# A change to a kernel

A Trainium2 kernel in raw Bass. Each change is traced through the code before it is run; then its result is given, and at the end why.

## The inputs

From the reference program:

~~~python
D_MODEL = 2048
BATCH = 1
SEQ = 512
DEPTH = 1
DEC_BATCH = 8
DEC_SEQ = 8
PAST_LEN = 4096
PAGE_SIZE = 128
N_META = 16
MIX_WIDTH = D_MODEL
GDN_HEAD_DIM = 128
GDN_HEADS = (MIX_WIDTH // 2) // GDN_HEAD_DIM
GDN_KEY_W = GDN_HEADS * GDN_HEAD_DIM
GDN_VAL_W = GDN_HEADS * GDN_HEAD_DIM
HG_HEAD_DIM = 128
HG_EXPAND = 128
HG_HEADS = (MIX_WIDTH - GDN_VAL_W) // HG_HEAD_DIM
HG_KEY_W = HG_HEADS * HG_EXPAND
HG_VAL_W = HG_HEADS * HG_HEAD_DIM
CONV_W = 4
CHUNK = 64
D_FF = 4 * D_MODEL
EPS = 1e-6
SPLIT_SIZES = (GDN_KEY_W, GDN_KEY_W, GDN_VAL_W, GDN_VAL_W, GDN_HEADS, GDN_HEADS,
               HG_KEY_W, HG_KEY_W, HG_VAL_W, HG_VAL_W)
N_IN = 2 * GDN_KEY_W + 2 * GDN_VAL_W + 2 * GDN_HEADS + 2 * HG_KEY_W + 2 * HG_VAL_W
kernel_name = "hymba_gdn_hgrn2_decoder_step"
_drawn_inputs = setup_inputs
def setup_inputs(seed: int = 0) -> dict:
    key = jax.random.key(seed)
    ks = jax.random.split(key, 20)
    f32 = jnp.float32
    nrm = lambda k, shape, s: jax.random.normal(k, shape, f32) * s
    dt = jnp.exp(jax.random.uniform(ks[9], (DEPTH, GDN_HEADS), f32)
                 * (math.log(0.1) - math.log(0.001)) + math.log(0.001))
    return {
        "x_prompt": nrm(ks[0], (BATCH, SEQ, D_MODEL), 1.0),
        "x_sample": nrm(ks[1], (DEC_BATCH, DEC_SEQ, D_MODEL), 1.0),
        "state_gdn_conv": nrm(ks[2], (DEPTH, DEC_BATCH, CONV_W - 1, 3 * GDN_KEY_W), 1.0),
        "state_gdn": nrm(ks[3], (DEPTH, DEC_BATCH, GDN_HEADS, GDN_HEAD_DIM, GDN_HEAD_DIM), 0.1),
        "state_hgrn": nrm(ks[4], (DEPTH, DEC_BATCH, HG_HEADS, HG_EXPAND, HG_HEAD_DIM), 0.5),
        "meta_tokens": nrm(ks[5], (N_META, D_MODEL), 1.0),
        "norm1_w": 1.0 + nrm(ks[6], (DEPTH, D_MODEL), 0.02),
        "w_in": nrm(ks[7], (DEPTH, D_MODEL, N_IN), D_MODEL ** -0.5),
        "conv_w": nrm(ks[8], (DEPTH, CONV_W, 3 * GDN_KEY_W), 0.5),
        "a_log": jnp.log(jax.random.uniform(ks[10], (DEPTH, GDN_HEADS), f32, 1.0, 16.0)),
        "dt_bias": dt + jnp.log(-jnp.expm1(-dt)),
        "gdn_norm_w": 1.0 + nrm(ks[11], (DEPTH, GDN_HEAD_DIM), 0.02),
        "hgrn_lb": nrm(ks[12], (DEPTH, HG_KEY_W), 0.1),
        "hgrn_norm_w": 1.0 + nrm(ks[13], (DEPTH, HG_HEAD_DIM), 0.02),
        "w_out": nrm(ks[14], (DEPTH, MIX_WIDTH, D_MODEL), MIX_WIDTH ** -0.5),
        "norm2_w": 1.0 + nrm(ks[15], (DEPTH, D_MODEL), 0.02),
        "w_up": nrm(ks[16], (DEPTH, D_MODEL, D_FF), D_MODEL ** -0.5),
        "w_down": nrm(ks[17], (DEPTH, D_FF, D_MODEL), D_FF ** -0.5),
        "final_norm_w": 1.0 + nrm(ks[18], (D_MODEL,), 0.02),
    }
def setup_inputs(seed=0):
    import zlib
    import numpy as np
    out = dict(_drawn_inputs(seed))
    spreads = {}
    factors = {'gdn_norm_w': 6.81, 'hgrn_norm_w': 6.804, 'norm2_w': 3.26, 'final_norm_w': 2.834}
    for name, (base, spread) in spreads.items():
        noise = np.random.default_rng([zlib.crc32(name.encode()), seed]).standard_normal(out[name].shape)
        drawn = base * np.exp(spread * noise) if base else spread * noise
        out[name] = __import__('jax').numpy.asarray(drawn.astype(out[name].dtype))
    for name, factor in factors.items():
        out[name] = (out[name] * factor).astype(out[name].dtype)
    return out
~~~

## The kernel

This version passes the check below. Parts that the changes do not touch are left out, as marked.

~~~python
from contextlib import ExitStack
import concourse.bass as bass
from concourse import mybir
F32 = mybir.dt.float32
F32R = mybir.dt.float32r
U8 = mybir.dt.uint8
ALU = mybir.AluOpType
ACT = mybir.ActivationFunctionType
AX = mybir.AxisListType
P = 128
D = 2048
KT = D // P
SB, ST = 8, 8
NS, NM, NP_ = SB * ST, 16, 512
T0 = NS + NM
N = T0 + NP_
HALF = N // 2
NW = 5
HEADS = 8
# ... lines 20 to 23 left out
TAPS = 4
PRE = TAPS - 1
USEQ = PRE + ST
UP0 = SB * USEQ
UW = UP0 + PRE + NM + NP_
# ... lines 29 to 32 left out
BIG = 1e18
LEVELS = [1, 2, 4, 8, 16, 32, 64]
# ... lines 35 to 43 left out
LAST_UP = MLP_U0 + GU * (GROUPS - 1) + 2 * FG
def w0(c):
# ... lines 46 to 52 stand in the diff
        eng.wait_ge(steps.sem, h * steps.n + i)
    steps.done(eng.tensor_tensor(spare[:, 0:1], spare[:, 1:2], spare[:, 1:2], ALU.add), name)
class Steps:
    def __init__(self, sem, names):
        self.sem, self.names, self.n = sem, list(names), len(names)
        self.next = 0
        assert len(set(self.names)) == self.n
    def done(self, ins, name):
        assert self.names[self.next % self.n] == name, (self.names[self.next % self.n], name)
        self.next += 1
        ins.then_inc(self.sem, 1)
    def wait(self, eng, name, h):
        eng.wait_ge(self.sem, h * self.n + (self.names.index(name) + 1))
def spread(stages, first, last):
    n = len(stages)
    return {s: first + (i * (last - first)) // max(n - 1, 1) for i, s in enumerate(stages)}
INV = [b for b in LEVELS if b > 1]
# ... lines 70 to 77 stand in the diff
START_DVE = ["params", "ssq0"] + [f"x{k}" for k in range(KT)] + ["ssum", "diag", "rstd", "lb0", "lb1", "lb2", "lb3",
             "one_lb", "dt", "clamp", "abs", "soft", "g", "b", "e_arg", "cols"]
# ... lines 80 to 98 left out
def hymba_kernel(nc, io):
    ctx = ExitStack()
    with ctx:
        def sb(name, shape, dt=F32, stack=ctx):
            return stack.enter_context(nc.sbuf_tensor(name, shape, dt))
        def sem(name):
            return ctx.enter_context(nc.semaphore(name))
        xT_dram = nc.dram_tensor("xT_scratch", [D, N], F32, kind="Internal").ap().rearrange("(k p) n -> p k n", p=P)
# ... lines 107 to 120 left out
        gdn_w, hg_w = (vecs[:, 2 * KT + HEADS + i:2 * KT + HEADS + i + 1] for i in range(2))
        eps = sb("eps", [P, 1])
        pool_spare, dve_spare = sb("pool_spare", [1, 4]), sb("dve_spare", [1, 2])
        rstd = sb("rstd", [P, N])
        with ExitStack() as s:
            x_tok = sb("x_tok", [P, NW, D], stack=s)
            xT = sb("xT", [P, KT, N], stack=s)
            conv_rows = sb("conv_rows", [TAPS * 3 * HEADS, P], stack=s)
# ... lines 129 to 161 stand in the diff
            for d in shape:
                n *= d
            v = tmp[:, top[0]:top[0] + n]
            top[0] += n
            assert top[0] <= 12200
            return v if len(shape) == 1 else v.rearrange("p (a b) -> p a b", a=shape[0])
# ... lines 168 to 175 left out
        r0T, r, vn = at(P), at(P), at(P)
        sc = at(2, P)
# ... lines 178 to 182 left out
        kb, vb, keb = (gate_f[:, i * N:i * N + N] for i in range(3))
        vx = gate_f[:, 0:(SB + 1) * P].rearrange("p (a b) -> p a b", a=SB + 1)
# ... lines 185 to 194 stand in the diff
            relu = sb("relu", [P, 2, N], stack=s)
            relu2 = sb("relu2", [P, N], stack=s)
# ... lines 197 to 203 left out
        main = [ctx.enter_context(nc.psum_tensor(f"main{i}", [P, 2, 512], F32)) for i in range(2)]
        mx = ctx.enter_context(nc.psum_tensor("mx", [P, 4, 512], F32))
        mxf = mx[:, :, :].rearrange("p b n -> p (b n)")
        def mains(t):
            return main[t % 2][:, :, 0:HALF]
        s_x = [sem(f"x_loaded{i}") for i in range(4)]
        s_small = sem("small_loaded")
        s_w = [sem(f"weights_loaded{i}") for i in range(RAW)]
        s_hi = sem("weights_hi")
        s_lo = sem("weights_lo")
        s_unit = sem("unit_done")
        s_evac = sem("tile_evacuated")
        s_k_hi = sem("operand_hi")
# ... lines 217 to 222 stand in the diff
        s_gst_out = sem("gdn_state_stored")
        s_gsc_out = sem("gdn_prompt_state_stored")
        s_hst = sem("hgrn_state_loaded")
        s_hst_out = sem("hgrn_state_stored")
        s_hsc_out = sem("hgrn_prompt_state_stored")
        s_gmix = sem("gdn_mix_stored")
        s_hmix = sem("hgrn_mix_stored")
# ... lines 230 to 245 left out
        s_fw = sem("final_w_loaded")
        gpe, gact, gdve, gpool = (Steps(sem("gdn_pe"), GDN_PE), Steps(sem("gdn_act"), GDN_ACT),
# ... lines 248 to 254 stand in the diff
                           Steps(sem("start_dve"), START_DVE))
        w_in = io["w_in"][0].rearrange("(k p) n -> p k n", p=P)
# ... lines 257 to 263 left out
        def _(sp):
            xs, xm, xp = io["x_sample"].rearrange("b t d -> (b t) d"), io["meta_tokens"], io["x_prompt"][0]
            for q in range(4):
                cols = slice(512 * q, 512 * q + 512)
                sp.dma_start(x_tok[0:NS, 0, cols], xs[:, cols]).then_inc(s_x[q], 16)
                sp.dma_start(x_tok[NS:T0, 0, cols], xm[:, cols]).then_inc(s_x[q], 16)
                sp.dma_start(x_tok[:, 1:NW, cols], xp[:, cols].rearrange("(c p) d -> p c d", p=P)).then_inc(s_x[q], 16)
# ... lines 271 to 302 left out
        def _(pool):
            step = [0]
            def built(ins):
                step[0] += 1
                ins.then_inc(s_mask, 1)
                pool.wait_ge(s_mask, step[0])
# ... lines 309 to 312 left out
            pool.dma_start(conv_rows[:, :], cw).then_inc(s_small, 16)
            pool.dma_start(vec_rows[0:KT, :], io["norm1_w"][0].rearrange("(k p) -> k p", p=P)).then_inc(s_small, 16)
            pool.dma_start(vec_rows[KT:2 * KT, :], io["norm2_w"][0].rearrange("(k p) -> k p", p=P)).then_inc(s_small, 16)
            pool.dma_start(vec_rows[2 * KT:2 * KT + HEADS, :],
                           io["hgrn_lb"][0].rearrange("(k p) -> k p", p=P)).then_inc(s_small, 16)
            pool.dma_start(vec_rows[2 * KT + HEADS:2 * KT + HEADS + 1, :], io["gdn_norm_w"]).then_inc(s_small, 16)
            pool.dma_start(vec_rows[2 * KT + HEADS + 1:2 * KT + HEADS + 2, :], io["hgrn_norm_w"]).then_inc(s_small, 16)
            built(pool.memset(ident[:, :], 0.0))
            keep(ident[:, :], [[-1, P]], 0, 1, ALU.not_equal, 1.0)
            built(pool.memset(ones[:, :], 1.0))
# ... lines 323 to 335 stand in the diff
            pool.dma_start(a_exp[HEADS:16, :], io["a_log"].rearrange("a n -> n a")).then_inc(s_small, 16)
            built(pool.memset(one_hot[:, :], 0.0))
            keep(one_hot[:, :], [[-1, 16]], 0, 1, ALU.not_equal, 1.0)
            built(pool.memset(run[:, :], 1.0))
            built(pool.memset(seq(run)[:, :, 0:1], 0.0))
            built(pool.memset(run[:, NS:NS + 1], 0.0))
# ... lines 342 to 352 left out
            for i, b in enumerate(LEVELS):
# ... lines 354 to 357 left out
                for c in range(NW):
# ... lines 359 to 373 stand in the diff
            def state1_of(name, h):
                ap = io[name][0, 0].rearrange("h k v -> k h v")
                return ap[:, h, :] if isinstance(h, int) else ap[:, bass.ds(h, 1), :].rearrange("k h v -> k (h v)")
# ... lines 377 to 387 stand in the diff
                settle(pool, pool_spare[:, 0:2], gset, "in", h)
                pool.dma_start(state[:, :, :], state_of("state_gdn", h)).then_inc(s_gst, 16)
            def hg_in(h):
                pool.wait_ge(s_gst_out, h * 16 + 16)
                settle(pool, pool_spare[:, 2:4], hset, "in", h)
                pool.dma_start(state[:, :, :], state_of("state_hgrn", h)).then_inc(s_hst, 16)
            def gdn_side(h, first):
                gact.wait(pool, "conv_out", h)
                settle(pool, pool_spare[:, 0:2], gset, "hist_out", h)
                pool.dma_start(cols(hist_s, h), hist_out[0:SB * PRE, :, :]).then_inc(s_hist_out, 16)
                pool.dma_start(cols(hist_p, h), hist_out[SB * PRE:, :, :]).then_inc(s_hist_out, 16)
                gdve.wait(pool, "at", h)
                for b in INV:
                    if b == 2:
                        if not first:
                            gpe.wait(pool, "p64", h - 1)
                    else:
                        gpe.wait(pool, f"p{b // 2}", h)
                    i = LEVELS.index(b)
                    gpool.done(pool.tensor_tensor(xl[:, :, :], aT[:, :, :],
                                                  masks[:, i:i + 1, :].to_broadcast([P, NW, P]), ALU.mult), f"x{b}")
                gdve.wait(pool, "sb", h)
                settle(pool, pool_spare[:, 0:2], gset, "sb", h)
                pool.dma_start(state_of("gdn_sample", h), state[:, :, :]).then_inc(s_gst_out, 16)
                gdve.wait(pool, f"sc_{NW - 1}", h)
                settle(pool, pool_spare[:, 0:2], gset, "sc", h)
                pool.dma_start(state1_of("gdn_prompt", h), sc[:, 0, :]).then_inc(s_gsc_out, 16)
                gdve.wait(pool, "y", h)
                settle(pool, pool_spare[:, 0:2], gset, "y", h)
                pool.dma_start(mixed(h, 0), go[:, :]).then_inc(s_gmix, 16)
            def hg_side(h):
                gdve.wait(pool, "y", h)
                pool.wait_ge(s_gmix, h * 16 + 16)
                pool.wait_ge(s_gsc_out, h * 16 + 16)
                settle(pool, pool_spare[:, 2:4], hset, "zero", h)
                hpool.done(pool.memset(ha, 0.0), "zero")
                hdve.wait(pool, "sb", h)
                settle(pool, pool_spare[:, 2:4], hset, "sb", h)
                pool.dma_start(state_of("hgrn_sample", h), state[:, :, :]).then_inc(s_hst_out, 16)
                hdve.wait(pool, f"sc_{NW - 1}", h)
                settle(pool, pool_spare[:, 2:4], hset, "sc", h)
                pool.dma_start(state1_of("hgrn_prompt", h), hsc[:, NW - 1, :]).then_inc(s_hsc_out, 16)
# ... lines 430 to 444 stand in the diff
            pool.wait_ge(s_gst_out, 16 * HEADS)
            pool.wait_ge(s_gsc_out, 16 * HEADS)
            pool.wait_ge(s_hst_out, 16 * HEADS)
            pool.wait_ge(s_hsc_out, 16 * HEADS)
            pool.wait_ge(s_gmix, 16 * HEADS)
            pool.wait_ge(s_hmix, 16 * HEADS)
            for k in range(KT):
                if k >= 4:
                    pool.wait_ge(s_k_lo, KT + k - 3)
                pool.dma_start(mix_in[:, k % 4, :], mix_dram[:, k, :]).then_inc(s_mixin[k % 4], 16)
            pool.dma_start(x1[:, :, :], xT_dram).then_inc(s_xT, 16)
# ... lines 456 to 482 left out
        def prompt(ap):
            return ap[:, T0:N].rearrange("p (c t) -> p c t", c=4)
        def level(ap, b):
            lo = 0 if b < 8 else NS if b == 8 else T0
            return ap[:, lo:N].rearrange("p (n t b) -> p n t b", t=2, b=b)
        def compact(ap, b):
            lo = (0 if b < 8 else NS if b == 8 else T0) // 2
# ... lines 490 to 492 left out
        def bank(i, a, n, rows=P):
            return mx[0:rows, i, a:a + n]
        def wins(i, n=NW, w=P):
            return mxf[:, 512 * i:512 * i + n * w].rearrange("p (c t) -> p c t", c=n)
# ... lines 497 to 501 left out
        def _(pe):
# ... lines 503 to 523 left out
            pe.wait_ge(s_small, 16 * 6)
            pe.wait_ge(s_mask, 5)
# ... lines 526 to 540 left out
            def start_k(k):
                if k % UK == 0:
                    pe.wait_ge(s_lo, k // UK + 1)
                pe.wait_ge(s_k_hi, k + 1)
                pe.wait_ge(s_k_lo, k + 1)
# ... lines 546 to 556 stand in the diff
            for c in range(1, NW):
                ins = mm(bank(0, w0(c), P) if c < 4 else bank(1, 0, P), ones[:, :], diag[:, c, :], start=True, stop=True)
# ... lines 559 to 578 left out
            def gdn(stage, h, first):
# ... lines 580 to 700 left out
                else:
                    assert stage == "out"
                    W(gact, "osq")
# ... lines 704 to 710 stand in the diff
                    pass
                elif stage == "turn_v":
                    gact.wait(pe, "oln", h)
                    hpe.done(turns(0, lambda c: win(hv, c), range(NW)), "turn_v")
                elif stage == "turn_k":
                    W(hdve, "kd")
                    if next_first is not None:
                        gdve.wait(pe, "conv_in", next_first)
# ... lines 719 to 760 left out
            def conv_in(h, first):
                pe.wait_ge(s_hist, h * 16 + 16)
# ... lines 763 to 793 left out
            for i0 in range(1):
                for j in range(4):
                    ready = None
                    if j < 2:
                        def ready(k):
                            pe.wait_ge(s_k_hi, KT + k + 1)
                            pe.wait_ge(s_k_lo, KT + k + 1)
# ... lines 801 to 805 left out
            def group(g, first):
                for j in range(2 * FG):
                    ready = None
                    if first and j < 2:
                        def ready(k):
                            pe.wait_ge(s_k_hi, 2 * KT + k + 1)
                            pe.wait_ge(s_k_lo, 2 * KT + k + 1)
# ... lines 813 to 839 left out
        def _(act):
            A = act.activation
            def hi(u_, ring):
                if isinstance(u_, int):
                    act.wait_ge(s_w[ring], 16 * (u_ // RAW + 1))
                    if u_ >= 2:
                        act.wait_ge(s_unit, u_ - 1)
                    A(w_hi[:, ring % 2], w_raw[:, ring], ACT.Copy).then_inc(s_hi, 1)
                else:
                    loop, per, base = u_
                    act.wait_ge(s_w[ring], loop * (16 * per // RAW) + 16 * (base // RAW + 1))
                    act.wait_ge(s_unit, loop * per + (base - 1))
                    A(w_hi[:, ring % 2], w_raw[:, ring], ACT.Copy).then_inc(s_hi, 1)
            def hi_at(loop, per, base):
# ... lines 854 to 873 stand in the diff
            cact.done(A(ssum[:, :], ssum[:, :], ACT.Ln, bias=eps[:, :], scale=1.0 / D), "ln")
            cact.wait(act, "ln", 0)
# ... lines 876 to 882 stand in the diff
                cdve.wait(act, "dt", 0)
                cact.done(A(bag1, bag, ACT.Exp, scale=-1.0), "b_exp")
# ... lines 885 to 894 left out
            def gdn(stage, h, first):
                W = lambda steps, name: steps.wait(act, name, h)
                done = gact.done
                if stage == "gates":
# ... lines 899 to 901 left out
                    done(A(hist_out[:, :, :], wins(0, 3)[0:(SB + 1) * PRE], ACT.Copy), "conv_out")
# ... lines 903 to 910 stand in the diff
                    W(gact, "ln")
                    done(A(gate, gate, ACT.Exp, scale=-1.0), "sig")
# ... lines 913 to 935 left out
                elif stage == "turn_r0":
                    W(gpe, "turn_r0")
                    done(A(r, bank(1, P, P), ACT.Copy), "r0")
# ... lines 939 to 944 stand in the diff
                    c0 = 0 if b <= 8 else 1
                    done(A(pc[:, c0:, :], wins(0, NW, 64)[:, c0:, :], ACT.Copy), stage)
# ... lines 947 to 967 left out
                elif stage == "out":
# ... lines 969 to 971 left out
                    done(A(rs[:, 1, :], rs[:, 1, :], ACT.Exp, scale=-0.5), "oexp")
# ... lines 973 to 994 stand in the diff
                    W(hdve, "kdarg")
                    done(A(hkd, hkd, ACT.Exp), "kdexp")
# ... lines 997 to 999 left out
                elif stage[0] == "l":
# ... lines 1001 to 1003 left out
                    done(A(v, v, ACT.Exp), f"e{b}")
                elif stage == "o":
# ... lines 1006 to 1014 stand in the diff
                    W(hact, "oln")
                    done(A(hl, hl, ACT.Exp, scale=-0.5), "oexp")
# ... lines 1017 to 1035 left out
            for k in range(KT):
                act.wait_ge(s_mixin[k % 4], 16 * (k // 4 + 1))
                act.wait_ge(s_unit, OUT_U0)
                A(h_hi[:, k, :], mix_in[:, k % 4, :], ACT.Copy).then_inc(s_k_hi, 1)
            def square(m, slot):
# ... lines 1041 to 1043 left out
                A(sq[:, slot, :], x1[:, m, :] if isinstance(m, int) else x1[:, bass.ds(m, 1), :].rearrange(
                    "p a n -> p (a n)"), ACT.Square).then_inc(s_sq, 1)
# ... lines 1046 to 1058 left out
            for k in range(KT):
                act.wait_ge(s_unit, MLP_U0)
                act.wait_ge(s_evac, OUT_T0 + k + 1)
                A(h_hi[:, k, :], x1[:, k, :], ACT.Copy, scale=norm2_w[:, k:k + 1]).then_inc(s_k_hi, 1)
            act.wait_ge(s_n2, 1)
            A(halves(rstd[:, :]), sums(0), ACT.Ln, bias=eps[:, :], scale=1.0 / D).then_inc(s_n2l, 1)
            act.wait_ge(s_n2l, 1)
            A(rstd[:, :], rstd[:, :], ACT.Exp, scale=-0.5).then_inc(s_n2l, 1)
            def up_square(g, j):
                act.wait_ge(s_evac, g * GT + (MLP_T0 + j + 1))
                A(u_hi[:, j, :], relu[:, j % 2, :], ACT.Square).then_inc(s_uhi, 1)
# ... lines 1070 to 1079 left out
            for m in range(0, KT, 2):
# ... lines 1081 to 1084 left out
                A(y[:, :, m * P:m * P + P], wins(0), ACT.Copy).then_inc(s_fin_copy, 1)
            act.wait_ge(s_fin_copy, KT)
            for c in range(NW):
# ... lines 1088 to 1090 left out
                A(mxf[:, :], y[:, c, :], ACT.Square, accum_out=fin[:, c:c + 1]).then_inc(s_fin, 1)
                act.wait_ge(s_fin, 3 * c + 1)
                A(fin[:, c:c + 1], fin[:, c:c + 1], ACT.Ln, bias=eps[:, :], scale=1.0 / D).then_inc(s_fin, 1)
                act.wait_ge(s_fin, 3 * c + 2)
                A(fin[:, c:c + 1], fin[:, c:c + 1], ACT.Exp, scale=-0.5).then_inc(s_fin, 1)
        @block.vector
        def _(dve):
            dve.memset(dve_spare[:, :], 0.0)
            TT, TS, STT = dve.tensor_tensor, dve.tensor_scalar, dve.scalar_tensor_tensor
            def lo(u_, ring, base=None):
                dve.wait_ge(s_hi, u_ + 1)
                TT(w_lo[:, ring % 2], w_raw[:, ring], w_hi[:, ring % 2].bitcast(F32), ALU.subtract).then_inc(s_lo, 1)
            def k_lo(src, k, n_, scale=None):
                dve.wait_ge(s_k_hi, n_ + 1)
                if scale is None:
                    TT(h_lo[:, k, :], src, h_hi[:, k, :].bitcast(F32), ALU.subtract).then_inc(s_k_lo, 1)
                else:
# ... lines 1108 to 1115 stand in the diff
            cdve.done(dve.memset(ssq[:, :, :], 1.0), "ssq0")
            for k in range(KT):
                cpe.wait(dve, f"turn{k}", 0)
                o = 2 * (k % 2)
# ... lines 1120 to 1125 stand in the diff
            lo(2, 2)
            cact.wait(dve, "exp", 0)
            cdve.done(TT(diag[:, :, :], ident[:, :].unsqueeze(1).to_broadcast([P, NW, P]),
                         ssum[:, :].unsqueeze(2).to_broadcast([P, NW, P]), ALU.mult), "diag")
            cpe.wait(dve, "rstd", 0)
            dve.tensor_copy(rstd[:, 0:w0(4)], bank(0, 0, w0(4)))
            cdve.done(dve.tensor_copy(rstd[:, w0(4):N], bank(1, 0, P)), "rstd")
            def end_arg(out, b, rows=P):
                for o, v in ((seq(out), seq(b)), (out[:, NS:T0].unsqueeze(1), b[:, NS:T0].unsqueeze(1)),
                             (prompt(out), prompt(b))):
                    n_, t = v.shape[1], v.shape[2]
# ... lines 1137 to 1143 stand in the diff
                cdve.wait(dve, "lb1", 0)
                cdve.done(TT(lb_tmp[:, 1, :], lb_tmp[:, 1, :], lb_tmp[:, 0, :], ALU.mult), "lb2")
                cdve.wait(dve, "lb2", 0)
                cdve.done(TT(lb[:, :], lb_tmp[:, 1, :], lb_tmp[:, 1, :], ALU.subtract), "lb3")
                cdve.wait(dve, "lb3", 0)
                cdve.done(TS(one_lb[:, :], lb[:, :], -1.0, 1.0, ALU.mult, ALU.add), "one_lb")
                dve.wait_ge(s_unit, 2)
                cdve.wait(dve, "rstd", 0)
                TT(halves(bag), mains(0)[0:16], halves(rstd[0:16, :]), ALU.mult).then_inc(s_evac, 1)
                dve.wait_ge(s_small, 16 * 8)
                dve.wait_ge(s_evac, 1)
                cdve.done(TS(bag, bag, dt_bias[:, 0:1], None, ALU.add), "dt")
            def small_rest():
                cact.wait(dve, "b_exp", 0)
                cdve.done(TS(bag1, bag1, BIG, None, ALU.min), "clamp")
# ... lines 1159 to 1167 left out
            def small_end():
                cpe.wait(dve, "cols", 0)
                dve.tensor_copy(b_col[:, :, :], bank(0, 0, 16 * NW).rearrange("p (c n) -> p c n", c=NW))
                cdve.done(dve.tensor_copy(e_col[:, :, :], bank(1, 0, 16 * NW).rearrange("p (c n) -> p c n", c=NW)), "cols")
            def evacuate(tile, j, h):
                p = mains(tile)
                if j >= 3:
                    dst = {3: gz, 4: hq, 5: hf, 6: hv, 7: hz}[j]
                    TT(halves(dst[:, :]), p, halves(rstd[:, :]), ALU.mult).then_inc(s_evac, 1)
# ... lines 1177 to 1181 left out
                TT(u[:, j, UP0 + PRE + n1:UW], p[:, 1, :], rstd[:, HALF:N], ALU.mult).then_inc(s_evac, 1)
            def convolve(j, h):
                o = conv[:, j, :]
                for t in range(TAPS):
                    if isinstance(h, int):
                        w = conv_w[:, t, j, h:h + 1]
                    else:
                        w = conv_w[:, t, j, bass.ds(h, 1)]
                    x = u[:, j, t:t + CW]
                    if t == 0:
                        dve.wait_ge(s_evac, h * 8 + (2 + j))
                        gdve.wait(dve, "conv_in", h)
                        ins = TS(o, x, w, None, ALU.mult)
                        ins.then_inc(s_tap, 1)
                    else:
                        dve.wait_ge(s_tap, h * 9 + (3 * j + t))
                        ins = STT(o, x, w, o, ALU.mult, ALU.add)
                        if t < TAPS - 1:
                            ins.then_inc(s_tap, 1)
                gdve.done(ins, f"conv_{j}")
            def gdn(stage, h, first):
                W = lambda steps, name: steps.wait(dve, name, h)
# ... lines 1204 to 1210 stand in the diff
                    W(gact, "exp")
                    done(TS(gate, gate, BIG, None, ALU.min), "clamp")
# ... lines 1213 to 1274 left out
                elif stage == "st0":
# ... lines 1276 to 1281 left out
                    if not first:
                        dve.wait_ge(s_gsc_out, h * 16)
# ... lines 1284 to 1314 left out
                dat = mx[:, i % 2, 64 * c0:NW * 64].rearrange("p (n b) -> p n b", b=b)
                hdve.done(dve.copy_predicated(right, msk, dat), f"a{b}")
# ... lines 1317 to 1330 stand in the diff
                    done(TS(hk, hf[:, :], pick(one_lb, h), None, ALU.mult), "k0")
                    W(hdve, "k0")
                    done(TT(hk, hk, heb, ALU.mult), "k")
# ... lines 1334 to 1340 stand in the diff
                    done(TT(hqe, hq[:, :], heb, ALU.mult), "qe")
                    W(hact, "kdexp")
                    W(hdve, "k")
# ... lines 1344 to 1349 stand in the diff
                    W(hpe, "turn_k")
                    done(dve.tensor_copy(hkdt, wins(2)), "kdt")
# ... lines 1352 to 1382 left out
                elif stage == "st0":
# ... lines 1384 to 1387 left out
                    W(hdve, "sb_scale")
# ... lines 1389 to 1398 stand in the diff
                    ins = dve.tensor_copy(u[:, j, 0:UP0].rearrange("p (b t) -> p b t", b=SB)[:, :, 0:PRE],
                                          bank(2, j * P, SB * PRE).rearrange("p (b t) -> p b t", b=SB))
# ... lines 1401 to 1407 left out
                gdve.done(dve.tensor_copy(last[:, :, n_:n_ + PRE], u[:, :, UW - PRE:UW]), "last")
            def head(h, first):
                for j in range(16):
# ... lines 1411 to 1413 left out
                    if first and j == 0:
                        dve.wait_ge(s_mask, MASK_STEPS)
                    lo(h * 16 + (3 + j), (3 + j) % RAW)
                    if j < 8:
                        for st, pos in HG_STAGES.items():
                            if pos // UK == j:
# ... lines 1420 to 1425 stand in the diff
                                small_start()
                            if j == 1:
# ... lines 1428 to 1435 stand in the diff
                        for st, pos in GDN_STAGES.items():
# ... lines 1437 to 1472 left out
            def group(g, first, last_):
                for j in range(GU):
# ... lines 1475 to 1478 left out
                    elif j <= 2 * FG:
                        if j % 2 == 0:
# ... lines 1481 to 1483 left out
                            STT(halves(relu[:, (j // 2 - 1) % 2, :]), mains(MLP_T0 + j // 2 - 1), 0.0,
                                halves(rstd[:, :]), ALU.max, ALU.mult).then_inc(s_evac, 1)
# ... lines 1486 to 1499 left out
            for m in range(1, KT, 2):
# ... lines 1501 to 1503 left out
                dve.tensor_copy(y[:, :, m * P:m * P + P], wins(2)).then_inc(s_fin_copy, 1)
            dve.wait_ge(s_fw, 16)
            for c in range(NW):
                dve.wait_ge(s_fin, 3 * c + 3)
                STT(y[:, c, :], y[:, c, :], fin[:, c:c + 1], final_w[:, :], ALU.mult, ALU.mult).then_inc(s_fin_dve, 1)
# ... lines 1509 to 1515 left out
def kernel(**inputs):
# ... lines 1517 to 1520 left out
    arrays, io = {}, {}
    for name in _INS:
        a = _np.ascontiguousarray(inputs[name])
        arrays[f"in_{name}"] = a
        io[name] = nc.dram_tensor(f"in_{name}", a.shape, mybir.dt.from_np(a.dtype), kind="ExternalInput").ap()
    for name, shape in _OUTS:
        io[name] = nc.dram_tensor(f"out_{name}", shape, F32, kind="ExternalOutput").ap()
# ... lines 1528 to 1530 left out
~~~

## The check

Each version is built for the chip and then run in the instruction-level simulator with its race detector on. The run must end, and the outputs must be finite and agree with the reference within bounds. A version can fail by a data race, a semaphore race, a deadlock, NaN or inf, wrong values, a read of memory that it has not written, or a refusal by the build. The simulator fills memory that was never written with NaN and refuses most reads of bytes that still belong to an earlier tile. The race detector takes semaphore waits and drains, with what follows from them, as order. Queue order serves between TensorE's matmuls and transposes, except in the row-tile case below; on another engine it does not order a compute instruction's write after an earlier compute instruction's read, whatever the distance. It also counts as data races, when nothing orders them, two engines on one PSUM bank and 32-partition quadrant, reads included; two matmuls from different row tiles of one tiling mode into one bank and quadrant; and two Pool instructions in which different Q7 cores both read or both write the same 16 partitions, the cores being counted from each operand's start partition. A wait on an engine's compute instruction covers its earlier compute instructions. Most reads of SBUF or PSUM bytes last written under another tensor's name are refused, padding included.

## Change 1, to the kernel above

~~~diff
--- before.py
+++ after.py
@@ -46,7 +46,7 @@
     return 0 if c == 0 else T0 + P * (c - 1)
 def wn(c):
     return T0 if c == 0 else P
-MASK_STEPS = 5 + 2 + 2 + 4 + 5 + 4 + 1 + len(LEVELS) * (3 + NW) + NW + 3
+MASK_STEPS = 5 + 1 + 2 + 2 + 4 + 5 + 4 + 1 + len(LEVELS) * (3 + NW) + NW
 def settle(eng, spare, steps, name, h):
     i = steps.names.index(name)
     if i or not isinstance(h, int) or h:
@@ -70,8 +70,8 @@
 T_STEPS = [f"{s}{b}" for b in INV[:-1] for s in ("p", "tp", "t")]
 GDN_STAGES = {"gates": 0, "norms": 14, "rows": 15, "scores": 20, "turn_v": 21, "turn_k": 22, "ws0": 23, "turn_r0": 24,
               **spread(["t1"] + T_STEPS + ["p64", "tp64", "vn0", "st0"]
-                       + [f"{s}_{c}" for c in range(1, NW) for s in ("ws", "vn", "st")] + ["out"], 25, 63)}
-HG_STAGES = {"gates": 1, "conv_in": 6, "turn_v": 8, "turn_k": 18, "stw": 20, "diag": 22,
+                       + [f"{s}_{c}" for c in range(1, NW) for s in ("ws", "vn", "st")], 25, 63)}
+HG_STAGES = {"gdn_out": 2, "gates": 3, "conv_in": 6, "turn_v": 8, "turn_k": 18, "stw": 20, "diag": 22,
              **spread([f"l{b}" for b in LEVELS] + ["o", "st0", "out"], 24, 58)}
 START_PE = ["conv_rows", "vec_rows"] + [f"turn{k}" for k in range(KT)] + ["rstd", "cols"]
 START_ACT = ["ln", "exp", "a", "lb", "b_exp", "b_ln", "b_sig", "s_exp", "s_ln", "e_exp"]
@@ -129,33 +129,32 @@
             vec_rows = sb("vec_rows", [2 * KT + HEADS + 2, P], stack=s)
             ssq = sb("ssq", [P, NW, 4], stack=s)
             ssum = sb("ssum", [P, NW], stack=s)
-            sq_dump = sb("sq_dump", [P, 512], stack=s)
-            diag = sb("diag", [P, NW, P], stack=s)
+        diag = x_tok[:, 0, 0:NW * P].rearrange("p (a b) -> p a b", a=NW)
         with ExitStack() as s:
+            tmp = sb("tmp", [P, 12200], stack=s)
+            u = sb("u", [P, 3, UW], stack=s)
+            gz = sb("gz", [P, N], stack=s)
+            hq, hf, hv, hz, ho = (sb(n, [P, N], stack=s) for n in ("hq", "hf", "hv", "hz", "ho"))
+            last = sb("last", [P, 3, (SB + 1) * PRE], stack=s)
+            hist_out = sb("hist_out", [(SB + 1) * PRE, 3, P], stack=s)
+            state = sb("state", [P, SB, P], stack=s)
+            beta_rows = sb("beta_rows", [16, N], stack=s)
+            b_rows = sb("b_rows", [16, N], stack=s)
+            b_col = sb("b_col", [P, NW, 16], stack=s)
+            e_col = sb("e_col", [P, NW, 16], stack=s)
+            lb = sb("lb", [P, HEADS], stack=s)
+            one_lb = sb("one_lb", [P, HEADS], stack=s)
+            lb_tmp = sb("lb_tmp", [P, 2, HEADS], stack=s)
+            hist_in = sb("hist_in", [P, 3, P], stack=s)
             masks = sb("masks", [P, len(LEVELS), P], stack=s)
             pmask = sb("pmask", [P, len(LEVELS), NW * 64], U8, stack=s)
             imask = sb("imask", [P, NW, P], U8, stack=s)
             causal = sb("causal", [P, NW, P], stack=s)
             seq_rows = sb("seq_rows", [P, SB + 1], stack=s)
             run = sb("run", [P, N], stack=s)
-            beta_rows = sb("beta_rows", [16, N], stack=s)
-            b_rows = sb("b_rows", [16, N], stack=s)
             one_hot = sb("one_hot", [16, 16], stack=s)
             dt_bias = sb("dt_bias_c", [16, 1], stack=s)
             a_exp = sb("a_exp", [16, 1], stack=s)
-            b_col = sb("b_col", [P, NW, 16], stack=s)
-            e_col = sb("e_col", [P, NW, 16], stack=s)
-            lb = sb("lb", [P, HEADS], stack=s)
-            one_lb = sb("one_lb", [P, HEADS], stack=s)
-            lb_tmp = sb("lb_tmp", [P, 2, HEADS], stack=s)
-            u = sb("u", [P, 3, UW], stack=s)
-            gz = sb("gz", [P, N], stack=s)
-            hq, hf, hv, hz = (sb(n, [P, N], stack=s) for n in ("hq", "hf", "hv", "hz"))
-            hist_in = sb("hist_in", [P, 3, P], stack=s)
-            last = sb("last", [P, 3, (SB + 1) * PRE], stack=s)
-            hist_out = sb("hist_out", [(SB + 1) * PRE, 3, P], stack=s)
-            state = sb("state", [P, SB, P], stack=s)
-            tmp = sb("tmp", [P, 12200], stack=s)
         top = [0]
         def at(*shape):
             n = 1
@@ -185,10 +184,11 @@
         sel = [tT.rearrange("p a b -> p (a b)")[0:16, 0:N], kdt.rearrange("p a b -> p (a b)")[0:16, 0:N]]
         go = qkv[:, 0, :]
         top[0] = 3 * CW
-        hl, hb, hk, heb, hkd, h_arg, hkk, ho, hqe = (at(N) for _ in range(9))
+        hl, hb, hk = (at(N) for _ in range(3))
+        hvx = at(SB + 1, P)
+        heb, hkd, h_arg, hkk, hqe = (at(N) for _ in range(5))
         hqq = at(HALF)
         hvt, hkdt, ha, hsc = (at(NW, P) for _ in range(4))
-        hvx = at(SB + 1, P)
         bag, bag1, bag2 = (conv_f[0:16, i * N:i * N + N] for i in range(3))
         with ExitStack() as s:
             x1 = sb("x1", [P, KT, N], stack=s)
@@ -217,6 +217,7 @@
         s_k_lo = sem("operand_lo")
         s_mask = sem("masks_built")
         s_spill = sem("xT_spilled")
+        s_padded = sem("conv_input_padded")
         s_hist = sem("history_loaded")
         s_hist_out = sem("history_stored")
         s_gst = sem("gdn_state_loaded")
@@ -248,7 +249,7 @@
                                   Steps(sem("gdn_dve"), GDN_DVE), Steps(sem("gdn_pool"), GDN_POOL))
         hpe, hact, hdve = (Steps(sem("hg_pe"), HG_PE), Steps(sem("hg_act"), HG_ACT), Steps(sem("hg_dve"), HG_DVE))
         hpool = Steps(sem("hg_pool"), HG_POOL)
-        gset = Steps(sem("gdn_traffic"), ["hist", "in", "hist_out", "sb", "sc", "y"])
+        gset = Steps(sem("gdn_traffic"), ["in", "hist_out", "sb", "sc", "y"])
         hset = Steps(sem("hg_traffic"), ["in", "zero", "sb", "sc", "y"])
         dset = Steps(sem("dve_settled"), ["diag"] + [f"l{b}" for b in LEVELS])
         cpe, cact, cdve = (Steps(sem("start_pe"), START_PE), Steps(sem("start_act"), START_ACT),
@@ -323,13 +324,13 @@
             built(pool.memset(eps[:, :], EPS))
             built(pool.memset(pool_spare[:, :], 0.0))
             assert step[0] == 5
-            for q in range(4):
-                cdve.wait(pool, f"x{4 * q + 3}", 0)
-                pool.dma_start(xT_dram[:, 4 * q:4 * q + 4, :], xT[:, 4 * q:4 * q + 4, :]).then_inc(s_spill, 16)
-            pool.wait_ge(s_spill, 16 * 4)
-            pool.wait_ge(s_k_lo, KT)
-            cdve.wait(pool, "rstd", 0)
-            cpe.wait(pool, "rstd", 0)
+            hist = io["state_gdn_conv"][0].rearrange("b j n -> (b j) n").rearrange("r (t n) -> r t n", t=3)
+            hist_s = io["conv_sample"][0].rearrange("b j n -> (b j) n").rearrange("r (t n) -> r t n", t=3)
+            hist_p = io["conv_prompt"][0].rearrange("b j n -> (b j) n").rearrange("r (t n) -> r t n", t=3)
+            def cols(ap, h):
+                return ap[:, :, h * P:h * P + P] if isinstance(h, int) else ap[:, :, bass.ds(h * P, P)]
+            built(pool.memset(hist_in[:, :, :], 0.0))
+            pool.dma_start(hist_in[0:SB * PRE, :, :], cols(hist, 0)).then_inc(s_hist, 16)
             built(pool.memset(dt_bias[:, :], 0.0))
             built(pool.memset(a_exp[:, :], 0.0))
             pool.dma_start(dt_bias[HEADS:16, :], io["dt_bias"].rearrange("a n -> n a")).then_inc(s_small, 16)
@@ -359,15 +360,15 @@
                     built(pool.tensor_copy(pmask[:, i, 64 * c:64 * c + 64].rearrange("p (n b) -> p n b", b=b), right))
             for c in range(NW):
                 built(pool.tensor_copy(imask[:, c, :], ident[:, :]))
-            built(pool.memset(u[:, :, :], 0.0))
-            built(pool.memset(hist_in[:, :, :], 0.0))
-            built(pool.memset(tmp[:, :], 0.0))
             assert step[0] == MASK_STEPS, step[0]
-            hist = io["state_gdn_conv"][0].rearrange("b j n -> (b j) n").rearrange("r (t n) -> r t n", t=3)
-            hist_s = io["conv_sample"][0].rearrange("b j n -> (b j) n").rearrange("r (t n) -> r t n", t=3)
-            hist_p = io["conv_prompt"][0].rearrange("b j n -> (b j) n").rearrange("r (t n) -> r t n", t=3)
-            def cols(ap, h):
-                return ap[:, :, h * P:h * P + P] if isinstance(h, int) else ap[:, :, bass.ds(h * P, P)]
+            for q in range(4):
+                cdve.wait(pool, f"x{4 * q + 3}", 0)
+                pool.dma_start(xT_dram[:, 4 * q:4 * q + 4, :], xT[:, 4 * q:4 * q + 4, :]).then_inc(s_spill, 16)
+            pool.wait_ge(s_spill, 16 * 4)
+            pool.wait_ge(s_k_lo, KT)
+            cdve.wait(pool, "rstd", 0)
+            cpe.wait(pool, "rstd", 0)
+            pool.memset(u[:, :, :], 0.0).then_inc(s_padded, 1)
             def state_of(name, h):
                 ap = io[name][0].rearrange("b h k v -> k b h v")
                 return ap[:, :, h, :] if isinstance(h, int) else ap[:, :, bass.ds(h, 1), :].rearrange("k b h v -> k b (h v)")
@@ -377,11 +378,9 @@
             def mixed(h, base):
                 return (mix_dram[:, base + h, :] if isinstance(h, int)
                         else mix_dram[:, bass.ds(h + base, 1), :].rearrange("p k n -> p (k n)"))
-            def hist_load(h, first):
-                if not first:
-                    gpe.wait(pool, "conv_in", h - 1)
-                settle(pool, pool_spare[:, 0:2], gset, "hist", h)
-                pool.dma_start(hist_in[0:SB * PRE, :, :], cols(hist, h)).then_inc(s_hist, 16)
+            def hist_load(h):
+                gpe.wait(pool, "conv_in", h)
+                pool.dma_start(hist_in[0:SB * PRE, :, :], cols(hist, h + 1)).then_inc(s_hist, 16)
             def gdn_in(h, first):
                 if not first:
                     pool.wait_ge(s_hst_out, h * 16)
@@ -430,15 +429,19 @@
                 hdve.wait(pool, "y", h)
                 settle(pool, pool_spare[:, 2:4], hset, "y", h)
                 pool.dma_start(mixed(h, HEADS), ho[:, :]).then_inc(s_hmix, 16)
-            hist_load(0, True)
             gdn_in(0, True)
+            hist_load(0)
             gdn_side(0, True)
-            with pool.Fori(1, HEADS) as h:
-                hist_load(h, False)
+            with pool.Fori(1, HEADS - 1) as h:
                 hg_in(h - 1)
                 hg_side(h - 1)
                 gdn_in(h, False)
+                hist_load(h)
                 gdn_side(h, False)
+            hg_in(HEADS - 2)
+            hg_side(HEADS - 2)
+            gdn_in(HEADS - 1, False)
+            gdn_side(HEADS - 1, False)
             hg_in(HEADS - 1)
             hg_side(HEADS - 1)
             pool.wait_ge(s_hist_out, 32 * HEADS)
@@ -546,11 +549,11 @@
                 ins = ktile(mains(0), k // UK, k % UK, h_hi, h_lo, k, k == 0, k == KT - 1)
                 if k % UK == UK - 1:
                     ins.then_inc(s_unit, 1)
-            for k in range(KT + 2):
+            for k in range(KT + 5):
                 if k < KT:
                     turn_x(k)
-                if k >= 2:
-                    start_k(k - 2)
+                if k >= 5:
+                    start_k(k - 5)
             cdve.wait(pe, "diag", 0)
             cdve.wait(pe, "x15", 0)
             mm(bank(0, 0, T0), ones[:, :], diag[:, 0, 0:T0], start=True, stop=True)
@@ -704,7 +707,9 @@
                     gpe.done(token_sums(0, rs[:, 0, :]), "out")
             def hg(stage, h, next_first):
                 W = lambda steps, name: steps.wait(pe, name, h)
-                if stage == "conv_in":
+                if stage == "gdn_out":
+                    gdn("out", h, False)
+                elif stage == "conv_in":
                     if next_first is not None:
                         conv_in(next_first, False)
                 elif stage == "gates":
@@ -854,20 +859,20 @@
                 hi(loop * per + base if isinstance(loop, int) else (loop, per, base), base % RAW)
             act.preload_act_table_set("natural_log_exp_and_others")
             act.wait_ge(s_mask, 5)
-            hi(0, 0)
-            hi(1, 1)
             cdve.wait(act, "params", 0)
             for q in range(4):
                 act.wait_ge(s_x[q], 48)
                 for k in range(4 * q, 4 * q + 4):
                     cdve.wait(act, f"x{k}", 0)
                     A(h_hi[:, k, :], xT[:, k, :], ACT.Copy, scale=vecs[:, k:k + 1]).then_inc(s_k_hi, 1)
+                if q < 2:
+                    hi(q, q)
                 cdve.wait(act, "ssq0", 0)
                 for c in range(NW):
                     rows = T0 if c == 0 else P
                     if NW * q + c:
                         act.wait_ge(s_dump, NW * q + c)
-                    A(sq_dump[0:rows, :], x_tok[0:rows, c, 512 * q:512 * q + 512], ACT.Square,
+                    A(main[1][0:rows, 0, :], x_tok[0:rows, c, 512 * q:512 * q + 512], ACT.Square,
                       accum_out=ssq[0:rows, c, q:q + 1]).then_inc(s_dump, 1)
             hi(2, 2)
             cdve.wait(act, "ssum", 0)
@@ -876,7 +881,7 @@
             cact.done(A(ssum[:, :], ssum[:, :], ACT.Exp, scale=-0.5), "exp")
             def small():
                 act.wait_ge(s_small, 16 * 8)
-                act.wait_ge(s_mask, MASK_STEPS)
+                act.wait_ge(s_padded, 1)
                 cact.done(A(a_exp[:, :], a_exp[:, :], ACT.Exp), "a")
                 cdve.wait(act, "lb0", 0)
                 cact.done(A(lb_tmp[:, 1, :], lb_tmp[:, 0, :], ACT.Exp), "lb")
@@ -903,8 +908,6 @@
                     W(gdve, "conv_2")
                     if not first:
                         hdve.wait(act, "y", h - 1)
-                        act.wait_ge(s_hmix, h * 16)
-                        act.wait_ge(s_hsc_out, h * 16)
                     done(A(gate, conv, ACT.Exp, scale=-1.0), "exp")
                     W(gdve, "clamp")
                     done(A(gate, gate, ACT.Ln, bias=1.0), "ln")
@@ -939,6 +942,8 @@
                 elif stage == "t1":
                     W(gpe, "t1")
                     done(A(tm, wins(2), ACT.Copy), "t1")
+                    if not first:
+                        act.wait_ge(s_hmix, h * 16)
                 elif stage[0] == "p":
                     W(gpe, stage)
                     b = int(stage[1:])
@@ -973,22 +978,22 @@
             def hg(stage, h):
                 W = lambda steps, name: steps.wait(act, name, h)
                 done = hact.done
-                if stage == "gates":
+                if stage == "gdn_out":
+                    gdn("out", h, False)
+                elif stage == "gates":
                     act.wait_ge(s_evac, h * 8 + 9)
                     done(A(hf[:, :], hf[:, :], ACT.Exp, scale=-1.0), "exp")
+                    done(A(ho[:, :], hz[:, :], ACT.Exp, scale=-1.0), "zexp")
                     gdve.wait(act, "y", h)
-                    act.wait_ge(s_gmix, h * 16 + 16)
-                    act.wait_ge(s_gsc_out, h * 16 + 16)
-                    done(A(ho, hz[:, :], ACT.Exp, scale=-1.0), "zexp")
                     W(hdve, "clamp")
                     done(A(hl, hf[:, :], ACT.Ln, bias=1.0), "ln")
                     done(A(hkd, hf[:, :], ACT.Ln, bias=1.0, scale=pick(lb, h)), "lnlb")
                     W(hact, "ln")
                     done(A(heb, hl, ACT.Exp, scale=-1.0), "sig")
                     W(hdve, "zclamp")
-                    done(A(ho, ho, ACT.Ln, bias=1.0), "zln")
+                    done(A(ho[:, :], ho[:, :], ACT.Ln, bias=1.0), "zln")
                     W(hact, "zln")
-                    done(A(ho, ho, ACT.Exp, scale=-1.0), "zsig")
+                    done(A(ho[:, :], ho[:, :], ACT.Exp, scale=-1.0), "zsig")
                     W(hdve, "b")
                     W(hdve, "k")
                     done(A(heb, hb, ACT.Exp), "eb")
@@ -1006,9 +1011,9 @@
                     W(hpe, "o0")
                     done(A(ho[:, 0:T0], bank(2, 0, T0), ACT.Copy), "o0")
                     W(hpe, "o")
-                    done(A(prompt(ho), wins(3, 4), ACT.Copy), "o")
+                    done(A(prompt(ho[:, :]), wins(3, 4), ACT.Copy), "o")
                     W(hact, "o")
-                    done(A(h_arg, ho, ACT.Square), "osq")
+                    done(A(h_arg, ho[:, :], ACT.Square), "osq")
                 elif stage == "out":
                     W(hpe, "out")
                     done(A(halves(hl), sums(2), ACT.Ln, bias=eps[:, :], scale=1.0 / P), "oln")
@@ -1108,8 +1113,6 @@
                     STT(h_lo[:, k, :], src, scale, h_hi[:, k, :].bitcast(F32), ALU.mult, ALU.subtract).then_inc(s_k_lo, 1)
             def scan(out, g, rows=P):
                 return dve.tensor_tensor_scan(out, run[0:rows, :], g, 0.0, ALU.mult, ALU.add)
-            lo(0, 0)
-            lo(1, 1)
             cpe.wait(dve, "vec_rows", 0)
             dve.tensor_copy(conv_w[:, :, :, :].rearrange("p w j h -> p (w j h)"), bank(0, 0, TAPS * 3 * HEADS))
             cdve.done(dve.tensor_copy(vecs[:, :], bank(1, 0, 2 * KT + HEADS + 2)), "params")
@@ -1120,6 +1123,8 @@
                 dve.tensor_copy(xT[:, k, 0:w0(4)], bank(o, 0, w0(4)))
                 cdve.done(dve.tensor_copy(xT[:, k, w0(4):N], bank(o + 1, 0, P)), f"x{k}")
                 k_lo(xT[:, k, :], k, k, vecs[:, k:k + 1])
+                if k in (3, 7):
+                    lo(k // 4, k // 4)
             dve.wait_ge(s_dump, 4 * NW)
             cdve.done(dve.tensor_reduce(ssum[:, :], ssq[:, :, :], AX.X, ALU.add), "ssum")
             dve.wait_ge(s_unit, 1)
@@ -1137,7 +1142,6 @@
                     ins = TT(o, v[:, :, t - 1:t].to_broadcast([rows, n_, t]), v, ALU.subtract)
                 return ins
             def small_start():
-                dve.wait_ge(s_mask, MASK_STEPS)
                 cdve.done(TT(lb_tmp[:, 0, :], lb_raw, lb_raw, ALU.subtract), "lb0")
                 cact.wait(dve, "lb", 0)
                 cdve.done(dve.reciprocal(lb_tmp[:, 0, :], lb_tmp[:, 1, :]), "lb1")
@@ -1204,7 +1208,6 @@
                 done = gdve.done
                 if stage == "gates":
                     if not first:
-                        dve.wait_ge(s_hmix, h * 16)
                         dve.wait_ge(s_hsc_out, h * 16)
                     TS(sel[0], beta_rows[:, :], pick(one_hot, h), None, ALU.mult)
                     done(TS(sel[1], b_rows[:, :], pick(one_hot, h + HEADS), None, ALU.mult), "sel")
@@ -1317,14 +1320,16 @@
             def hg(stage, h, nxt):
                 W = lambda steps, name: steps.wait(dve, name, h)
                 done = hdve.done
-                if stage == "conv_in":
+                if stage == "gdn_out":
+                    gdn("out", h, False)
+                elif stage == "conv_in":
                     if nxt is not None:
                         history(nxt)
                 elif stage == "gates":
                     W(hact, "exp")
                     done(TS(hf[:, :], hf[:, :], BIG, None, ALU.min), "clamp")
                     W(hact, "zexp")
-                    done(TS(ho, ho, BIG, None, ALU.min), "zclamp")
+                    done(TS(ho[:, :], ho[:, :], BIG, None, ALU.min), "zclamp")
                     W(hact, "lnlb")
                     W(hact, "sig")
                     done(TT(hl, hkd, hl, ALU.subtract), "g")
@@ -1334,7 +1339,7 @@
                     W(hdve, "g")
                     done(scan(hb, hl), "b")
                     W(hact, "zsig")
-                    done(TT(hz[:, :], hz[:, :], ho, ALU.mult), "zs")
+                    done(TT(hz[:, :], hz[:, :], ho[:, :], ALU.mult), "zs")
                     W(hdve, "b")
                     done(end_arg(hkd, hb), "kdarg")
                     W(hact, "eb")
@@ -1344,6 +1349,7 @@
                     done(TT(hkd, hkd, hk, ALU.mult), "kd")
                 elif stage == "turn_v":
                     W(hact, "vt")
+                    dve.wait_ge(s_gmix, h * 16 + 16)
                     done(TT(hvx, hvt[:, 0:1, :].to_broadcast([P, SB + 1, P]),
                             seq_rows[:, :].unsqueeze(2).to_broadcast([P, SB + 1, P]), ALU.mult), "vx")
                 elif stage == "turn_k":
@@ -1389,10 +1395,10 @@
                     done(TT(state[:, :, :], state[:, :, :], wins(0, SB), ALU.add), "sb")
                 elif stage == "out":
                     W(hact, "oexp")
-                    done(STT(ho, ho, hg_w, hl, ALU.mult, ALU.mult), "y1")
+                    done(STT(ho[:, :], ho[:, :], hg_w, hl, ALU.mult, ALU.mult), "y1")
                     W(hdve, "y1")
                     W(hdve, "zs")
-                    done(TT(ho, ho, hz[:, :], ALU.mult), "y")
+                    done(TT(ho[:, :], ho[:, :], hz[:, :], ALU.mult), "y")
             def history(h):
                 gpe.wait(dve, "conv_in", h)
                 for j in range(3):
@@ -1420,6 +1426,7 @@
                                 if not first:
                                     hg(st, h - 1, h)
                                 elif st == "conv_in":
+                                    dve.wait_ge(s_padded, 1)
                                     history(0)
                         if first:
                             if j == 0:
@@ -1428,8 +1435,8 @@
                                 small_rest()
                             if j == 4:
                                 small_end()
-                        if j in (2, 4, 6):
-                            convolve(j // 2 - 1, h)
+                        if j in (4, 5, 6):
+                            convolve(j - 4, h)
                         if j == 6:
                             save_last(h)
                     else:
~~~

### Trace

1. The hunks in order.
- `MASK_STEPS`: one early step added, three late ones dropped.
- Stage tables: GDN "out" leaves `GDN_STAGES`. `gdn_out` enters `HG_STAGES` at 2, and "gates" moves to 3.
- SBUF: `sq_dump` and the tensor `diag` go, and `diag` becomes a view of `x_tok[:, 0, 0:640]`. The second stack is reordered with `tmp` first, and `ho` becomes a tensor.
- `tmp` carving: `hvx` moves up and `ho` leaves.
- Semaphore `s_padded` is new. `gset` loses "hist".
- Pool start: the history load, masks and the `dt_bias`/`a_exp` DMAs (on `s_small`) move ahead of the xT spill. The memset of `tmp` is gone, and the memset of `u` now signals `s_padded`.
- `hist_load(h)` fetches head h+1, and the Pool loop is split.
- PE: the lag of `start_k` grows from 2 to 5, and `gdn_out` is added.
- ACT: `hi(0)`/`hi(1)` are delayed, squares go to `main[1]` bank 0, and the waits for `s_hmix`, `s_gmix`, `s_gsc_out` and `s_hsc_out` move or go.
- DVE: `lo(0)`/`lo(1)` are delayed, waits move, and the convolve slots become 4, 5, 6.

2. `MASK_STEPS` was 5+2+2+4+5+4+1+56+5+3 = 87. It is now 5+1+2+2+4+5+4+1+56+5 = 85. The built memset of `hist_in` is added early; the built memsets of `u`, `hist_in` and `tmp` leave the end. 87+1-3 = 85, so the assert holds.

3. Stage order. Positions 0 to 63 go to slots by `pos // UK`, HG stages in j<8 and GDN stages in j>=8. Head 0 emits GDN steps without the out group, the loop body starts with `gdn("out", h - 1)`, and later emits the GDN stages of h. `Steps.done` therefore sees the same cyclic order of names, with the waits on h-1. The build assert does not fire on the printed lines.

4. Addresses, with the stack laid out from a common base. Start stack: `x_tok` 40960 B (0 to 40960), `xT` 37888 (to 78848), `conv_rows` 512, `vec_rows` 512, `ssq` 80, `ssum` 20, ending near 79972.
New stack: `tmp` 48800, `u` 7428 (56228), `gz` and five more at 2368 each (70436), `last` 324, `hist_out` 1536, `state` 4096 (76392), two row tensors (81128), `b_col`/`e_col` 640, `lb`/`one_lb`/`lb_tmp` 128 (81896). `hist_in` then starts near 81900, with `masks` and the rest behind it. Do the early Pool writes hit the start data? No: everything built early lies above 79972.

5. `diag` over `x_tok`. The DVE writes it after `cact.wait(dve, "exp", 0)`, behind `dve.wait_ge(s_dump, 4 * NW)` and all the `turn{k}` waits. ACT and PE reads of `x_tok` are complete then. `bag` lies in bytes 0 to 7104 of `tmp` at most and is written after `cdve.wait(dve, "rstd", 0)`, which follows the PE's reads of `diag`. This closes.

6. Squares into `main[1][0:rows, 0, :]`: fp32 to PSUM, legal for ScalarE. The printed start matmuls use `mains(0)` (`main[0]`) and `mx`. The PE reaches later tiles only after `cdve.wait(pe, "diag", 0)`, which follows all 20 `s_dump` steps. Lines 526 to 540 are left out; the printed lines show no conflict.

7. xT overlap. Pool still waits for `s_spill` 64, `s_k_lo` KT and "rstd" before `pool.memset(u...)`. The DVE's mask wait no longer implies the spill, but `dve.wait_ge(s_padded, 1)` stands in slot 0 of head 0 ahead of `history(0)`, and ACT's `small` waits for it too. The printed writes to `u`, `gz`, `hq` and the rest come later. This closes.

8. The small loads. Pool issues six DMAs on `s_small`: `conv_rows`, two norm rows, `hgrn_lb`, `gdn_norm_w`, `hgrn_norm_w`. Together they give 96, and the PE waits `pe.wait_ge(s_small, 16 * 6)` before it transposes `conv_rows` and `vec_rows`.
DMAs 7 and 8 follow: `pool.dma_start(dt_bias[HEADS:16, :], ...).then_inc(s_small, 16)` and the `a_exp` one. What keeps them from counting toward 96?
Before the change, Pool first executed `cdve.wait(pool, "rstd", 0)` and `cpe.wait(pool, "rstd", 0)`. PE's "rstd" step lies after its wait for 96, so that wait was already met when the seventh DMA was issued.

9. After the change, the Pool lines between DMA 6 and DMA 7 are all in the diff or printed, apart from hidden mask-free lines around the printed ones: memsets through `built`, the history DMA on `s_hist`, and two more memsets. `built` waits only on `s_mask`, which Pool itself increments. The hunk at 323 to 335 shows no wait for `s_small`, for the PE or for "rstd". The spill waits now stand after the masks. So all eight DMAs may be in flight while the PE waits for 96.

10. Values by hand. Suppose `vec_rows` norm2 has 10 of its 16 completions and the other five early DMAs have all 16: 90. Six completions of the `dt_bias` DMA make 96, and the PE proceeds while part of `vec_rows` has not landed. The Trainium skill, in "DMA: Bandwidth & Descriptors", says that the participating engines finish independently and that two DMAs in flight sharing one semaphore can satisfy a wait early; it also says that DMAs on one queue are not ordered. The common SWDGE queue therefore does not help. The waits of DVE and ACT for `16 * 8` are sound, being the full total; the one for 96 is not.

11. Does another PE wait repair it? `pe.wait_ge(s_mask, 5)` concerns the first five memsets only, all earlier than DMA 7. The printed PE lines hold nothing else. The wait can be met by different increments.

12. Remaining places. History: initial load plus `hist_load(0)` and 1 to 6 gives eight loads. Each overwrite follows `gpe.wait(pool, "conv_in", h)`, and that PE step had waited `h * 16 + 16`, so `s_hist` has no two loads open. Removing "hist" from `gset` leaves calls in the order in, hist_out, sb, sc, y, matching the list.
`ho`: the store of h-1 is awaited by ACT at "t1" of head h (`s_hmix`), before "zexp" of h. `hvx` now waits for `s_gmix` first. Whether unzeroed `tmp` is read anywhere depends partly on left-out lines. All of this comes later than the PE's first wait.

13. Weighing. The fault of steps 8 to 11 is at the very start and does not depend on timing for a detector that goes by order: the 96 threshold on `s_small` has eight unordered contributors. The same looseness leaves the PE's reads of `conv_rows`/`vec_rows` unordered with their loads, so a data race is the second reading. The wait itself is met first, so a semaphore race is the forecast.

Verdict before the run: it fails with a semaphore race (chance of passing: 7 in 100).

### Result

The version failed with a semaphore race.

~~~text
SemaphoreRace: PE (I-1176) waits for semaphore $104 small_loaded >= 96, which can be met by Pool (I-541) (incremented it to 16), Pool (I-542) (incremented it to 32), Pool (I-543) (incremented it to 48), Pool (I-544) (incremented it to 64), Pool (I-545) (incremented it to 80), Pool (I-546) (incremented it to 96) and also by Pool (I-543) (incremented it to 48), Pool (I-544) (incremented it to 64), Pool (I-545) (incremented it to 80), Pool (I-546) (incremented it to 96), Pool (I-566) (incremented it to 112), Pool (I-567) (incremented it to 128): on hardware the wait may pass after either.
~~~

## Trying a fix

Steps 8 to 11 found it: PE (I-1176) waits for `small_loaded` >= 96, meant for I-541 to I-546, and I-566 and I-567 (`dt_bias`, `a_exp`) can fill it. They must follow the six counted completions; one Pool wait supplies that and leaves every count alone.

~~~diff
--- before.py
+++ after.py
@@ -334,4 +334,5 @@
             built(pool.memset(dt_bias[:, :], 0.0))
             built(pool.memset(a_exp[:, :], 0.0))
+            pool.wait_ge(s_small, 16 * 6)
             pool.dma_start(dt_bias[HEADS:16, :], io["dt_bias"].rearrange("a n -> n a")).then_inc(s_small, 16)
             pool.dma_start(a_exp[HEADS:16, :], io["a_log"].rearrange("a n -> n a")).then_inc(s_small, 16)
~~~

Pool's wait needs all six early loads, so the last two increments come after everything the PE counts. Those loads depend on no other engine, so no cycle arises, and the waits for 128 keep their total. `MASK_STEPS` and the space are untouched. The remaining risk is a second fault hidden so far: the unzeroed `tmp`, or the relaxed waits over its shared bytes, which rest partly on left-out lines. Chance of passing: 77 in 100.

The patched version passed the check.

The pass confirms that the count of 96 is now safe in the check's model; it was not run on a chip. The patch cures the fault and retains the early placement, but Pool's remaining mask work no longer overlaps the six loads. "They must follow the six counted completions" is too strong: following the PE's wait, or counting on another semaphore with the waits for 128 changed to match, would also do. The risks named in the forecast did not show.

## Why change 1 failed

The deciding rule is that a wait for a count below the total does not prove that chosen DMAs have landed, unless every other increment is ordered after the wait or after the increments that it counts. The Trainium skill's "DMA: Bandwidth & Descriptors" supports it: a later DMA's early completions can fill the count. Before the change, the two "rstd" waits on Pool gave the first order. A chip could therefore transpose rows that have not landed.

The trace in hindsight. The forecast was right, and by the real cause. Steps 8 to 10 decided it, and the case in step 10 recounts correctly: 5 × 16 + 10 = 90, plus 6.

Some details are loose, without effect on the forecast. Step 11 calls the first five mask steps memsets, but they are four memsets and the `keep` on `ident`. Step 9 allows for hidden lines between DMA 6 and DMA 7, but every line there is printed. It also leans on the left-out body of `keep`, and step 11 on printed PE lines alone; the message settles both for this wait.

Steps 5, 6 and 12 rest partly on left-out lines. The patched version retains those parts and passes, which clears the doubts over `diag`, the squares in `main[1]` and the unzeroed `tmp` in the simulator only. The data race named second in step 13 would have the same root, and the patched version shows none.

To carry over. When DMAs are moved earlier past a wait, recount every threshold on the semaphore they increment: a wait for less than the total of all DMAs that may then be in flight does not show that the intended ones have landed, unless every other increment is ordered after the wait or after the increments that it counts.
